# A change to a kernel

A Trainium2 kernel in raw Bass. Each change is traced through the code before it is run; then its result is given, and at the end why.

## The inputs

From the reference program:

~~~python
D_MODEL = 1024
BATCH = 1
SEQ = 256
DEPTH = 2
GRID_W = 64
CTX_LEN = 256
D_MIX = 1024
HEAD_DIM = 64
EPS = 1e-6
A_GROUPS = 4
A_WIDTH = A_GROUPS * HEAD_DIM
CHUNK = 128
B_HEADS = 8
B_KV_HEADS = 2
B_GROUP = B_HEADS // B_KV_HEADS
B_WIDTH = B_HEADS * HEAD_DIM
B_KV_WIDTH = B_KV_HEADS * HEAD_DIM
Q_BLOCK = 128
ATTN_SCALE = HEAD_DIM ** -0.5
ROPE_THETA = 10000.0
HALF_ROT = HEAD_DIM // 2
ROPE_FREQS = HALF_ROT // 2
C_HEADS = 4
C_WIDTH = C_HEADS * HEAD_DIM
M_CHUNK = 128
F_BIAS_LO = 3.0
F_BIAS_HI = 6.0
SPLIT_SIZES = (A_WIDTH, A_WIDTH, A_WIDTH,
               B_WIDTH, B_KV_WIDTH, B_KV_WIDTH, B_WIDTH,
               C_WIDTH, C_WIDTH, C_WIDTH, C_WIDTH, C_WIDTH, 4 * C_HEADS)
D_IN = 3 * A_WIDTH + 2 * B_WIDTH + 2 * B_KV_WIDTH + 5 * C_WIDTH + 4 * C_HEADS
N_MIXERS = 4
N_HEADS = D_MODEL // HEAD_DIM
RMS_EPS = 1e-6
NEG_INF = -1e30
ATTN_QBLOCK = 128
MOBA_BLOCK = 256
MOBA_TOPK = 3
MOBA_QCHUNK = 32
MLA_HEADS = N_HEADS
MLA_Q_LORA = 3 * D_MODEL // 8
def setup_inputs(seed=0):
    out = dict(first_inputs(seed))
    for name, value in second_inputs(seed + 1).items():
        if name != "x":
            out[name + "_2"] = value
    return out
def setup_inputs(seed=0):
    import zlib
    import numpy as np
    out = dict(_drawn_inputs(seed))
    spreads = {}
    factors = {'b_ada': 4.994,
     'g_norm': 6.622,
     'b_s': 8.0,
     'g_q': 8.0,
     'g_k': 8.0,
     'g_head': 8.0,
     'norm_mix_2': 5.507,
     'norm_final_2': 2.846,
     'b_q_norm_2': 8.0,
     'b_kv_norm_2': 8.0,
     'ffn_conv_b_2': 3.706}
    for name, (base, spread) in spreads.items():
        noise = np.random.default_rng([zlib.crc32(name.encode()), seed]).standard_normal(out[name].shape)
        drawn = base * np.exp(spread * noise) if base else spread * noise
        out[name] = jnp.asarray(drawn.astype(out[name].dtype))
    for name, factor in factors.items():
        out[name] = (out[name] * factor).astype(out[name].dtype)
    return out
~~~

## The kernel

This version passes the check below. Parts that the changes do not touch are left out, as marked.

~~~python
from contextlib import ExitStack
import numpy as np
import concourse.bass as bass
from concourse import mybir
F32 = mybir.dt.float32
F32R = mybir.dt.float32r
ALU = mybir.AluOpType
ACT = mybir.ActivationFunctionType
AXX = mybir.AxisListType.X
P = 128
D = 1024
KD = D // P
SEQ, CTX = 256, 256
T = SEQ + CTX
# ... lines 15 to 35 left out
NVEC = _vec_layout()
CON = {}
# ... lines 38 to 47 left out
def shape_constants():
    c = np.zeros((P, NCON), np.float32)
    def put(name, a, rows=slice(0, P)):
        lo, hi = CON[name]
# ... lines 52 to 61 left out
    used = (gate_row | max_row)[:, None]
# ... lines 63 to 93 left out
ADA, IN, OUT, QKV, WO_A, LAT, UQ, UKV, WO_B, FFN_ORDER = 12, 13, 4, 12, 4, 3, 3, 2, 4, 33
def ffn_order():
    order = [("gate", 0), ("up", 0)]
    for c in range(NF):
        if c + 1 < NF:
            order += [("gate", c + 1), ("up", c + 1)]
        order.append(("down", c))
    return order
IN_BLOCK = {"au": 0, "av": 1, "az": 2, "bq0": 3, "bq1": 4, "bkv": 5, "bz0": 6, "bz1": 7, "cq": 8, "ck": 9, "cv": 10,
            "co": 11, "cz": 12}
IN_NAMES = (("ck", "bkv", "cv", "bq0", "bq1", "cq", "au", "av", "az", "bz0", "bz1", "cz", "co"),
            ("ck", "bkv", "cv", "bq0", "bq1", "cq", "au", "av", "az", "bz0", "bz1", "cz", "co"))
# ... lines 106 to 111 stand in the diff
class Signals:
    def __init__(self, nc, ctx, known):
        self.nc, self.ctx, self.known = nc, ctx, known
        self.sems, self.value, self.reached, self.raiser = {}, {}, {}, {}
        self.seen, self.alias = {}, {}
    def sem(self, kind):
        if kind not in self.sems:
            self.sems[kind] = self.ctx.enter_context(self.nc.semaphore(kind))
            self.value[kind] = 0
        return self.sems[kind]
    def raises(self, key, by=1):
        sem = self.sem(key[0])
        self.value[key[0]] += by
        assert key not in self.reached, key
        self.reached[key] = self.value[key[0]]
        return sem, by
    def when(self, key):
        return self.sem(key[0]), 1 if self.known is None else self.known[key]
    def due(self, eng, *keys):
        points = []
        for key in keys:
            while not isinstance(key, list) and key in self.alias:
                key = self.alias[key]
            if isinstance(key, list):
                points += self.due(eng, *key)
            elif key is not None:
                sem, value = self.when(key)
                who = (str(eng.engine), key[0])
                if self.seen.get(who, 0) < value:
                    self.seen[who] = value
                    points.append((sem, value))
        return points
class Use:
    def __init__(self, mem, name, n, fill, free, before):
        self.mem, self.empty = mem, before
        kind = name.rstrip("0123456789")
        self.full = (f"{kind}_filled_by_{fill}", name, n)
        self.read = {who: (f"{kind}_read_by_{who}", name, n) for who in free}
        self.freed = list(self.read.values())
class Buffer:
    def __init__(self, name, mem):
        self.name, self.mem, self.n, self.before = name, mem, 0, []
    def take(self, fill, free):
        u = Use(self.mem, self.name, self.n, fill, free, self.before)
        self.n += 1
        self.before = u.freed
        return u
class Ring:
    def __init__(self, name, mems):
        self.buffers, self.n = [Buffer(f"{name}{i}", m) for i, m in enumerate(mems)], 0
    def take(self, fill, free=("dve",)):
        self.n += 1
        return self.buffers[(self.n - 1) % len(self.buffers)].take(fill, free)
    def last_reads(self):
        return [k for b in self.buffers for k in b.before]
class Stage:
    def __init__(self, name):
        self.name = name
        self.pe = self.act = self.dve = self.pool = None
class Piece:
    pass
def program(nc, known, stream, vecs, con, x_in, gate_w, gate_b, b_s, w_s, out):
    with ExitStack() as ctx:
        sg = Signals(nc, ctx, known)
        raises, when, due, alias = sg.raises, sg.when, sg.due, sg.alias
        kdup_read, gm_mixed = [None], {}
        def sb(name, shape, dt=F32):
            return ctx.enter_context(nc.sbuf_tensor(name, shape, dt))
        X = sb("X", [P, KD, T])
        OPH, OPL = sb("OPH", [P, KD, T], F32R), sb("OPL", [P, KD, T], F32R)
        RAW, SPLIT, TILES = 3, 2, 8
        raw = [sb(f"raw{i}", [P, CHUNK]) for i in range(RAW)]
        whi = [sb(f"whi{i}", [P, CHUNK], F32R) for i in range(SPLIT)]
        wlo = [sb(f"wlo{i}", [P, CHUNK], F32R) for i in range(SPLIT)]
        C = sb("C", [P, NCON])
        V = sb("V", [P, NVEC])
        PROJ = sb("PROJ", [P, 21 * T])
        VB = sb("VB", [P, TT, P])
        VA = sb("VA", [P, TT, C_HEADS, HD + 1])
# ... lines 191 to 197 stand in the diff
        BS = sb("BS", [P, 2, 2, P])
        WST = sb("WST", [P, 4, P])
        MOD = sb("MOD", [P, 2, 24, 2])
        GAIN = sb("GAIN", [P, 2, 2, KD])
        COND = sb("COND", [P, 2 * KD + 30])
# ... lines 203 to 220 left out
        def con_(name):
            return C[:, CON[name][0]:CON[name][1]]
# ... lines 223 to 235 left out
        ident = con_("ident")
        QB, KB, CQ, CK, AU, AZ, BZ, CZ, CO = 0, 4, 5, 7, 9, 11, 13, 17, 19
        twin = [ctx.enter_context(nc.psum_tensor(f"bank{2 * i}", [P, 2, 512], F32)) for i in range(4)]
        banks = Ring("bank", [twin[i // 2][:, i % 2] for i in range(8)]).buffers
# ... lines 240 to 246 left out
        PBANK, ORBANK = ring_of(banks[0:2]), ring_of(banks[6:8])
# ... lines 248 to 257 left out
        def take(n, split=True, at=None):
# ... lines 259 to 297 left out
        def split_lo(dve, upto):
            while done["lo"] < min(upto, len(split_list)):
# ... lines 300 to 305 left out
                for h in range(2):
# ... lines 307 to 309 left out
                    nc.vector.tensor_tensor(c.w[1][:, part], c.raw[:, part], c.w[0][:, part].bitcast(F32),
                                                 ALU.subtract).then_inc(*raises(c.lo[h]))
# ... lines 312 to 316 left out
        def tick(who):
            return raises((f"{who}_step", sg.value.get(f"{who}_step", 0) + 1))
        def ticked(who):
            return sg.sem(f"{who}_step"), sg.value[f"{who}_step"]
# ... lines 321 to 325 left out
        class AdaPair:
            def __init__(self, l, i, cs, room):
                self.l, self.i, self.cs, self.room = l, i, cs, room
                for c in cs:
                    c.used = ("ada_chunk_used", c.i)
            def take(self, ring, copied_by="dve"):
                self.row, self.turned = ring.take("pe", (copied_by,)), ring.take("pe", ("dve",))
            def multiply(self, e, n):
# ... lines 334 to 341 left out
                mm.then_inc(*raises(c.used))
# ... lines 343 to 377 left out
            def __init__(self, pairs, ring, after):
                self.pairs, self.ring, self.steps = pairs, ring, 2 * len(pairs) + 1
                self.after = after
# ... lines 381 to 540 left out
        def norm(name, src, nk, n, width, ready, gain, shift=None, dst=0, op_free=None, in_place=False,
                 gain_ready=None):
# ... lines 543 to 632 left out
            def __init__(self, name, src, nk, reader=("act",)):
                self.name, self.src, self.nk = name, src, nk
                self.sq = [tile.take("act", ("pe",)) for _ in range(nk)]
                self.tot = ABANK.take("pe", reader)
                self.full = ("square_sum", name)
                self.sq[-1].freed[:] = [self.full]
# ... lines 639 to 652 left out
        def inverse_root(e, name, out, src, scale, ready, read):
# ... lines 654 to 660 left out
            nc.scalar.activation(out, out, ACT.Exp, scale=-0.5).then_inc(*raises(("factor_made", name)))
        def scaled_operand(name, src, nk, gain, ready, op_free, lo, dst=0, summed=None, gain_ready=None):
# ... lines 663 to 699 left out
        class SplitOperand:
            def __init__(self, name, blocks, n, ready, op_free):
                self.name, self.blocks, self.n, self.ready, self.op_free = name, blocks, n, ready, op_free
# ... lines 703 to 712 left out
            def block(self, k):
                return [("y_hi_made", self.name, k), ("y_lo_made", self.name, k)]
        class Job:
# ... lines 716 to 722 stand in the diff
            for j in jobs:
                j.u = (j.ring or bank or GBANK).take("pe", (j.who,))
                for part in j.parts:
                    if part[0] is not None:
                        part[0].used = j.u.full
            mine = [c for j in jobs for c, *_ in j.parts if c is not None]
            first = mine[0]
            def fill_bank(e, j):
                for point in due(e, j.u.empty):
                    e.wait_ge(*point)
                for n, (c, o, nk, pair) in enumerate(j.parts):
# ... lines 734 to 740 stand in the diff
                    if n == 0 and j.after_first is not None:
                        j.after_first(e)
# ... lines 743 to 791 left out
        def cols(c, k, lo, n, width=256):
# ... lines 793 to 795 left out
        def fm_jobs(c, n, who, evict, first_token=0, order=range(KD)):
# ... lines 797 to 803 left out
        def tm_parts(c, lo, n, tts, at=0, first_token=0):
            return [(c, lambda m, i=i: m[:, at + i * n:at + (i + 1) * n], KD,
                     lambda k, tt=tt: (op(k, first_token + tt * P, P), cols(c, k, lo, n))) for i, tt in enumerate(tts)]
        def fill(who, e, t, ins_out, ins_in, u):
            for point in due(e, t.empty):
                e.wait_ge(*point)
            copy_out(who, ins_out, ins_in).then_inc(*raises(t.full))
        def copy_out(who, ins_out, ins_in, func=ACT.Copy, scale=1.0):
            if who == "act":
                return nc.scalar.activation(ins_out, ins_in, func, scale=scale)
            return nc.vector.tensor_copy(ins_out, ins_in)
        def projections(l, op_block, chunks_in):
# ... lines 816 to 818 left out
            def to(at, who, func=ACT.Copy, tokens=n):
                def evict(e, u, t, view):
                    dst = proj(at, 2)[:, :, 0:tokens] if t is None else proj(at + t)[:, 0, :]
                    copy_out(who, dst, view, func).then_inc(*raises(u.read[who]))
# ... lines 823 to 922 left out
        class HeadNorms:
            def __init__(self, l, pr, last_scored):
                self.l, self.last_scored, self.ring = l, last_scored, BESIDE
                n = T if l == 0 else SEQ
                self.blocks = {"k": (KB, T, vec("g_qk", 2 * l + 1), pr.keys)}
                for b in range(4):
                    self.blocks[b] = (QB + b, n, vec("g_qk", 2 * l), pr.q[b])
                self.t, self.tot, self.k_ready, self.q_ready = {}, {}, [], {}
# ... lines 931 to 938 left out
            def scale(self, b):
                l, (at, m, g, ready), st = self.l, self.blocks[b], stage(f"qk{self.l}_scale")
                t, tot = self.t[b], self.ring.take("pe", ("act",))
                def pe(e):
                    for point in due(e, t.full, tot.empty, ("constants_loaded",)):
                        e.wait_ge(*point)
                    nc.tensor.matmul(tot.mem[:, 0:m], con_("blk"), t.mem[:, 0:m], start=True, stop=True).then_inc(
# ... lines 946 to 963 left out
            def rotate_keys(self):
# ... lines 965 to 968 left out
                def pe(e):
                    kn = proj(KB)[:, 0, :]
                    for kv in range(2):
# ... lines 972 to 976 left out
                        nc.tensor.matmul(plain[kv].mem[:], con_("dup")[:, half], kn, start=True, stop=True).then_inc(
                            *raises(plain[kv].full))
                def dve(e):
                    for kv in range(2):
# ... lines 981 to 983 left out
                        nc.vector.tensor_tensor(tv, turned[kv].mem[:, 0:SEQ], con_("sin1"), ALU.mult).then_inc(
# ... lines 985 to 987 left out
                        nc.vector.tensor_copy(KDUP[:, kv, SEQ:T], plain[kv].mem[:, SEQ:T]).then_inc(*tick("dve"))
# ... lines 989 to 995 left out
            def rotate(self, b):
# ... lines 997 to 1000 left out
                def pe(e):
                    for point in due(e, ("head_scaled", l, b), turned.empty):
                        e.wait_ge(*point)
                    nc.tensor.matmul(turned.mem[:, 0:SEQ], con_("rot16"), x, start=True, stop=True).then_inc(
                        *raises(turned.full))
                def dve(e):
                    for point in due(e, turned.full):
                        e.wait_ge(*point)
                    nc.vector.tensor_tensor(t.mem[:, 0:SEQ], turned.mem[:, 0:SEQ], con_("sin1"), ALU.mult).then_inc(
                        *raises(turned.read["dve"]))
                    nc.vector.tensor_tensor(x, x, con_("cos1"), ALU.mult).then_inc(*tick("dve"))
                    for point in due(e, turned.freed):
                        e.wait_ge(*point)
                    e.wait_ge(*ticked("dve"))
# ... lines 1015 to 1036 stand in the diff
                return self.O[k].freed
            def pe_step(self, e, n):
                what, p = n
                if what == "score":
                    for point in due(e, self.ready(p), [u.empty for u in self.S[p]]):
                        e.wait_ge(*point)
                    pairs_ = [[part(p, r) for r in range(2)] for part in self.parts]
                    for i, heads in enumerate(pairs_):
                        for b in range(2):
# ... lines 1046 to 1055 stand in the diff
                            e.wait_ge(*point)
                        for b in range(3):
                            mm = nc.tensor.transpose(self.T[p][r].mem[:, b * P:(b + 1) * P],
                                                     self.E[p][r].mem[:, b * P:(b + 1) * P], ident)
                        mm.then_inc(*raises(self.T[p][r].full))
                if what == "weigh":
                    for point in due(e, self.full[p], self.O[p].empty, self.v_ready(p)):
                        e.wait_ge(*point)
                    for at, kb, col in ((0, 0, 0), (P, 0, P), (2 * P, 1, P)):
                        for r in range(2):
                            rows = slice(64 * r, 64 * r + 64)
                            mm = nc.tensor.matmul(self.O[p].mem[rows, col:col + P], self.v(kb, 2 * p + r),
                                                  self.E[p][r].mem[:, at:at + P], start=at < 2 * P, stop=at != P,
                                                  skip_group_check=True)
                    mm.then_inc(*raises(self.E[p][1].read["pe"]))
            def step(self, e, who, n):
                (self.act_step if who == "act" else self.dve_step)(e, *n)
            def dve_step(self, e, what, p):
                if what == "max":
                    for point in due(e, [u.full for u in self.S[p]]):
# ... lines 1076 to 1083 stand in the diff
                if what == "norm":
                    for point in due(e, self.S[p][1].read["act"]):
                        e.wait_ge(*point)
# ... lines 1087 to 1090 left out
                if what == "out":
# ... lines 1092 to 1094 left out
                    nc.vector.tensor_tensor(OPL[:, p, self.lo:self.lo + SEQ], o.mem[:, 0:SEQ],
                                            OPH[:, p, self.lo:self.lo + SEQ].bitcast(F32), ALU.subtract).then_inc(
                        *raises(o.read["dve"]))
            def act_step(self, e, what, p):
# ... lines 1099 to 1109 left out
                if what == "out":
                    o = self.O[p]
                    for point in due(e, self.E[p][1].read["pe"]):
                        e.wait_ge(*point)
# ... lines 1114 to 1125 stand in the diff
                    for point in due(e, ("sum_inverted", self.name, p)):
                        e.wait_ge(*point)
                    for r in range(2):
                        for b, (at, n) in enumerate(((0, P), (P, SEQ))):
                            x, i = self.E[p][r].mem[:, at:at + n], 2 * b + r
                            nc.gpsimd.tensor_tensor(x, x, STAT[:, p, 1, i:i + 1].broadcast_to([P, n]), ALU.mult).then_inc(
                                *raises(("p_normed", self.name, p, r) if b else ("p_part_normed", self.name, p, r)))
        class HeadPairs:
            def __init__(self, name, blocks, ready, lag, scores):
                self.name, self.blocks, self.ready, self.lag = name, blocks, ready, lag
                self.rings = scores
                self.n = len(blocks)
                self.steps, self.units = self.n + lag + 3, self.n
                self.S, self.E, self.T, self.O, self.full = [], [], [], [], []
# ... lines 1140 to 1155 left out
            def scores(self, e, j):
# ... lines 1157 to 1159 left out
                for r, h, rows in self.heads(j):
                    nc.tensor.matmul(self.S[j][r].mem[:, 0:nkb * P], proj(QB + p)[rows, 0, c0:c0 + P],
                                     KDUP[rows, h // 4, kb0 * P:(kb0 + nkb) * P], start=True,
                                     stop=True).then_inc(*raises(self.S[j][r].full))
            def turn(self, e, j):
                p, c0, kb0, nkb = self.blocks[j]
                for r in range(2):
# ... lines 1167 to 1171 left out
                    mm.then_inc(*raises(self.T[j][r].full))
            def weigh(self, e, j):
# ... lines 1174 to 1181 left out
                mm.then_inc(*raises(self.E[j][1].read["pe"]))
# ... lines 1183 to 1224 left out
            def take_turned(self, e, who, j):
# ... lines 1226 to 1229 left out
                copy_out(who, self.E[j][r].mem[:, 0:n], self.T[j][r].mem[:, 0:n]).then_inc(*raises(self.full[j][r]))
# ... lines 1231 to 1276 left out
            def __init__(self, l, pr, ws_key):
                self.l, self.pr, self.ws_key = l, pr, ws_key
                self.ring = BESIDE if l == 0 else OPAIR
                self.ntt = TT if l == 0 else SEQ // P
                self.nh, self.n = self.ntt // 2, self.ntt * P
                self.mean, self.var = RS[:, 0, 0:4 * self.ntt], RS[:, 1, 0:4 * self.ntt]
                self.groups = AV[:, 0:self.ntt].rearrange("p t g d -> p (t g) d")
# ... lines 1284 to 1369 left out
        class Recurrent:
            def __init__(self, l, pr):
                self.l, self.pr = l, pr
                self.ntt = TT if l == 0 else SEQ // P
                self.units = {}
# ... lines 1375 to 1684 left out
            def finish(self, tt):
                st, l, u = stage(f"chunk{self.l}_finish"), self.l, self.units[tt]
                A = [banks[2 + r].take("pe", ("dve",)) for r in range(2)]
# ... lines 1688 to 1747 left out
            def __init__(self, l, pr, last):
                self.l, self.pr, self.last = l, pr, last
                self.ring = BESIDE if l == 0 else ring_of(banks[4:6])
                self.ntt = TT if l == 0 else SEQ // P
                self.n, self.ng = self.ntt * P, 2 * self.ntt
                self.r = LF[:, 0].rearrange("p d t h -> p (d t h)")[:, 0:2 * self.ng]
                self.h = [proj(CQ + j)[:, 0, 0:self.n] for j in range(2)]
# ... lines 1755 to 1852 left out
            def __init__(self, product):
                self.product = product
# ... lines 1855 to 1866 left out
        class Jobs:
            def __init__(self, product):
                self.product = product
            def take_step(self, n):
                pass
            def pe_step(self, e, n):
                what, i = n
                if what == "fill":
                    self.product.fill_bank(e, self.product.jobs[i])
            def step(self, e, who, n):
                what, i = n
                if what == who:
                    self.product.empty_bank(e, who, self.product.jobs[i])
            def pool_step(self, e, n):
                pass
# ... lines 1882 to 1927 left out
        def rotate(name, n_groups, group, nb, lhsT, cos, sin, ready, tables_ready=None):
# ... lines 1929 to 1971 left out
        def ffn(l, ready, op_free, lo, hidden):
# ... lines 1973 to 2009 left out
            def narrow(e, c, ch):
# ... lines 2011 to 2021 left out
                mm.then_inc(*raises(ch.used))
# ... lines 2023 to 2112 left out
        def mla_latent(op_block, lo):
            jobs = []
            for i, c in zip((2, 1, 0), take(LAT)):
# ... lines 2116 to 2119 left out
                jobs += fm_jobs(c, SEQ, "act", evict, lo)
            s = product("mla_latent", jobs, op_block)
            s.pe = s.act = s.dve = None
            return s
# ... lines 2124 to 2130 stand in the diff
                for a in range(0, nb, 2):
                    m = min(2, nb - a)
                    parts = [(c, lambda m, j=j: m[:, j * SEQ:(j + 1) * SEQ], 3,
                              lambda k, b=a + j, c=c, nb=nb: (cols(c, k, P * b, P, P * nb), op(k, 0, SEQ)))
                             for j in range(m)]
                    def evict(e, u, at=at, m=m):
                        for point in due(e, factor_ready):
                            e.wait_ge(*point)
                        nc.vector.scalar_tensor_tensor(
                            QN[:, at:at + m, :], u.mem[:, 0:m * SEQ].rearrange("p (a b) -> p a b", b=SEQ), 96 ** -0.5,
                            factor(3).unsqueeze(1).broadcast_to([P, m, SEQ]), ALU.mult,
# ... lines 2142 to 2151 stand in the diff
                parts = [(c, lambda m, j=j: m[:, j * SEQ:(j + 1) * SEQ], 2,
                          lambda k, b=a + j: (cols(c, k, b * P, P, 1024), op(3 + k, 0, SEQ))) for j in range(2)]
                def evict(e, u, a=a):
                    for point in due(e, factor_ready):
                        e.wait_ge(*point)
                    rr = factor(2).unsqueeze(1).broadcast_to([P, 2, SEQ])
# ... lines 2158 to 2167 stand in the diff
                for tt in range(2):
                    parts = [(c, lambda m: m[:], 2, lambda k, tt=tt, half=half: (
                        op(3 + k, tt * P, P), cols(c, k, 512 * half, 512, 1024)))]
                    def evict_v(e, u, tt=tt, half=half):
                        for point in due(e, columns_ready):
                            e.wait_ge(*point)
# ... lines 2174 to 2182 stand in the diff
            t = tile.take("dve", ("dve",))
            kr = lat(5)
            def pe(e):
                for point in due(e, ready, bank.empty):
                    e.wait_ge(*point)
                nc.tensor.matmul(bank.mem[:, 0:SEQ], con_("rot16"), kr, start=True, stop=True).then_inc(
                    *raises(bank.full))
            def dve(e):
                for point in due(e, bank.full, t.empty):
                    e.wait_ge(*point)
                nc.vector.tensor_tensor(t.mem[:, 0:SEQ], bank.mem[:, 0:SEQ], con_("sinm"), ALU.mult).then_inc(
                    *raises(bank.read["dve"]))
                nc.vector.tensor_tensor(kr, kr, con_("cosm"), ALU.mult).then_inc(*tick("dve"))
                for point in due(e, bank.freed):
                    e.wait_ge(*point)
                e.wait_ge(*ticked("dve"))
# ... lines 2199 to 2201 left out
                nc.vector.tensor_tensor(kr, kr, factor(0), ALU.mult).then_inc(*raises(("shared_key_given",)))
# ... lines 2203 to 2215 left out
        for l in range(2):
# ... lines 2217 to 2232 left out
            job = pr.given
            if l == 0:
# ... lines 2235 to 2263 left out
                order, fill_ = (2, 3, 0, 1), ["au_0", "au_1", "av_0", "av_1", "az_0", "az_1", "bz_0", "bz_1", "bz_2",
# ... lines 2265 to 2387 left out
            wo = w_out_product(l, wo_chunks, sp.block, gate_made[l].made())
# ... lines 2389 to 2392 left out
        def plain_norm(name, gains, k0, ready, op_free, in_place=False):
            return norm(name, x_block, KD, SEQ, D, ready, lambda v, k: vec(gains, k0 + k), op_free=op_free,
                        in_place=in_place)
        low, high = 0, SEQ
        class Extra:
            def __init__(self, pes, acts, dves):
                self.pes, self.acts, self.dves, self.steps = pes, acts, dves, 1000
# ... lines 2400 to 2444 left out
        qkv.jobs[0].after_first = lambda e: sum1.add(e, range(6, KD))
# ... lines 2446 to 2448 left out
        def mix0_dve(e):
# ... lines 2450 to 2453 left out
            nc.vector.tensor_tensor(factor(2), con_("cos2"), factor(1), ALU.mult).then_inc(*raises(("moba_cos",)))
            nc.vector.tensor_tensor(factor(3), con_("sin2"), factor(1), ALU.mult).then_inc(*raises(("moba_sin",)))
        qkv.jobs[2].after_first = lambda e: turn_factor("moba", fbank, factor(1), e, ("mix0_factor",))
        mix0 = Extra({0: lambda e: sum2.add(e, range(KD))},
                     {0: mix0_act}, {0: mix0_dve, 1: lambda e: take_columns("moba", fbank, 0, e)})
        rt = rotate("moba_rotate", 8, lambda i: qkv.qk[:, 2 * i:2 * i + 2, :], 2, con_("rot32"), factor(2), factor(3),
                    lambda i: qkv.pair[i], [("moba_cos",), ("moba_sin",)])
        rows = lambda r: slice(64 * r, 64 * r + 64)
# ... lines 2462 to 2468 stand in the diff
        F, A, V_ = (lambda name, what=what: [(qkv_jobs, (what, qkv.at[name]))] for what in ("fill", "act", "dve"))
        Ra, Rb = (lambda i, what=what: [(rt, (what, i))] for what in ("turn", "add"))
        s_, n_, t_, w_ = (lambda p, names=names: [(at, (what, p)) for what in names] for names in
                          (("score", "max", "exp"), ("norm",), ("turn", "turned"), ("weigh", "out")))
        W = lambda i, ks: [(beside, (i, ks))]
        plan = [F("q0"), A("q0"), V_("q0"), F("k0"), A("k0"), [(mix0, 0)], V_("k0"), [(mix0, 1)],
# ... lines 2475 to 2487 left out
        ff = ffn(0, wo.block, qkv.used, high, low)
        sumx = SquareSum("norm_mix1", x_block, KD, ("act", "dve"))
        op1 = scaled_operand("norm_mix1", x_block, KD, lambda k: vec("norm_mix", KD + k), ff.block, ff.operand_used,
                             high, summed=sumx)
        normalised_stage("norm_mix1", op1, sumx, lambda e: None, lambda e: None)
        la = mla_latent(op1.block, high)
        la.jobs[0].after_first = lambda e: sumx.add(e, range(6, KD))
# ... lines 2495 to 2497 left out
        opkv = scaled_operand("kv_norm", lambda k: lat(3 + k), 2, lambda k: vec("kv_norm", k),
                              lambda k: lat_ready(3 + k), ff.used, low, dst=3)
        opq = scaled_operand("q_norm", lat, 3, lambda k: vec("q_norm", k), lat_ready, ff.used, low)
        la.jobs[2].after_first = lambda e: sumkv.add(e, range(2))
# ... lines 2502 to 2533 left out
        KV, KVF, KVC, QO, QF, KEY, X1 = range(7)
        mix1 = Extra({KVC: lambda e: turn_factor("mla", fbank2, factor(2), e, ("factor_made", "kv_norm")),
                      QF: lambda e: sumq.add(e, range(3)), KEY: key.pe},
                     {X1: mix1_act, KV: kv_act, KVF: latent_act(sumkv, factor(2)), QO: q_act,
                      QF: latent_act(sumq, factor(3))},
# ... lines 2539 to 2552 stand in the diff
                                                                                 64 * (p % 2) + 32 * r + 32)
# ... lines 2554 to 2587 stand in the diff
        @block.sync
        def _(sp):
            sp.dma_start(V[:], vecs).then_inc(*raises(("vecs_loaded",), 16))
            lo_, hi_ = CON["ident"][0], CON["cond_rows"][1]
# ... lines 2592 to 2617 left out
        def _(pe):
# ... lines 2619 to 2622 left out
        def _(act):
# ... lines 2624 to 2627 left out
        def _(dve):
# ... lines 2629 to 2632 left out
        def _(pool):
# ... lines 2634 to 2719 left out
~~~

## The check

Each version is built for the chip and then run in the instruction-level simulator with its race detector on. The run must end, and the outputs must be finite and agree with the reference within bounds. A version can fail by a data race, a semaphore race, a deadlock, NaN or inf, wrong values, a read of memory that it has not written, or a refusal by the build. The simulator fills memory that was never written with NaN and refuses most reads of bytes that still belong to an earlier tile. The race detector takes semaphore waits and drains, with what follows from them, as order. Queue order serves between TensorE's matmuls and transposes, except in the row-tile case below; on another engine it does not order a compute instruction's write after an earlier compute instruction's read, whatever the distance. It also counts as data races, when nothing orders them, two engines on one PSUM bank and 32-partition quadrant, reads included; two matmuls from different row tiles of one tiling mode into one bank and quadrant; and two Pool instructions in which different Q7 cores both read or both write the same 16 partitions, the cores being counted from each operand's start partition. A wait on an engine's compute instruction covers its earlier compute instructions. Most reads of SBUF or PSUM bytes last written under another tensor's name are refused, padding included.

## Change 1, to the kernel above

~~~diff
--- before.py
+++ after.py
@@ -106,6 +106,7 @@
 HEAD_ORDER = (0, 2, 1, 3)
 N_CHUNKS = 2 * (ADA + IN + OUT) + QKV + WO_A + LAT + UQ + UKV + WO_B + 2 * FFN_ORDER
 UQ_JOBS = ((("r0", "n0"), ("n1", "r1"), ("n2",)), (("n3", "r2"), ("n4", "n5"), ("r3",)), (("n6", "n7"),))
+MLA_ORDER = ("K0", "K1", "Q0", "Q1", "K2", "K3", "Q2", "V0", "V1", "Q3", "Q4", "V2", "V3", "Q5", "Q6")
 UQ_BLOCKS = tuple(sum(len(job) for job in names) for names in UQ_JOBS)
 LAG = 2
 Y_ORDER = (0, 1, 6, 7, 2, 3, 4, 5)
@@ -191,7 +192,8 @@
         KTM = sb("KTM", [P, TT, C_HEADS, HD])
         AV = sb("AV", [P, TT, 4, HD])
         KDUP = sb("KDUP", [P, 2, T])
-        TILE = [sb(f"TILE{i}", [P, 512]) for i in range(TILES)]
+        TWIN = [sb(f"TILE{2 * i}", [P, 2, 512]) for i in range(TILES // 2)]
+        TILE = [TWIN[i // 2][:, i % 2] for i in range(TILES)]
         GWF = PROJ[:, 10240:10496].rearrange("p (l k n) -> p l k n", l=2, n=16)
         GWH, GWL = sb("GWH", [P, 2, KD, 16], F32R), sb("GWL", [P, 2, KD, 16], F32R)
         GB = sb("GB", [P, 2, 16])
@@ -716,7 +718,7 @@
             def __init__(self, parts, who, evict, turn=None):
                 self.parts, self.who, self.evict, self.turn = parts, who, evict, turn
                 self.after_first = None
-                self.ring = None
+                self.ring = self.op_block = None
         def product(name, jobs, op_block, bank=None):
             s = stage(name)
             s.limit = None
@@ -734,7 +736,7 @@
                     for point in due(e, [("gate_w_hi",), ("gate_w_lo",)] if c is None else c.lo):
                         e.wait_ge(*point)
                     for k in range(nk):
-                        for point in due(e, op_block(k)):
+                        for point in due(e, (j.op_block or op_block)(k)):
                             e.wait_ge(*point)
                         w, x = pair(k)
                         mm = products(o(j.u.mem), w, x, k == 0, k == nk - 1)
@@ -1015,22 +1017,22 @@
                     nc.vector.tensor_tensor(x, x, t.mem[:, 0:SEQ], ALU.add).then_inc(*raises(t.read["dve"]))
                 st.pe, st.dve = pe, dve
         class CausalPairs:
-            def __init__(self, name, parts, v, ready, v_ready, turned_by, lo):
+            def __init__(self, name, parts, v, ready, v_ready, turned_by, masked_by, lo):
                 self.name, self.parts, self.v, self.ready, self.v_ready = name, parts, v, ready, v_ready
-                self.turned_by, self.lo = turned_by, lo
+                self.turned_by, self.masked_by, self.lo = turned_by, masked_by, lo
                 self.S, self.E, self.T, self.O, self.full = {}, {}, {}, {}, {}
                 self.twin = twin[1]
             def take_step(self, n):
                 what, p = n
                 if what == "score":
                     self.S[p] = [b.take("pe", ("act",)) for b in banks[2:4]]
-                    self.E[p] = [tile.take("act", ("pe",)) for _ in range(2)]
+                    self.E[p] = [b.take("act", ("pe",)) for b in tile.buffers[2 * (p % 4):2 * (p % 4) + 2]]
                     self.E[p][0].freed[:] = [self.E[p][1].read["pe"]]
                 if what == "turn":
-                    self.T[p] = [b.take("pe", (who,)) for b, who in zip(banks[4:6], self.turned_by)]
-                    self.full[p] = [(f"turned_by_{who}", self.name, p, r) for r, who in enumerate(self.turned_by)]
+                    self.T[p] = [b.take("pe", (self.turned_by,)) for b in banks[4:6]]
+                    self.full[p] = [(f"turned_by_{self.turned_by}", self.name, p)]
                     for r in range(2):
-                        self.T[p][r].freed[:] = [self.full[p][r]]
+                        self.T[p][r].freed[:] = self.full[p]
                 if what == "weigh":
                     self.O[p] = ORBANK.take("pe", ("act", "dve"))
             def block(self, k):
@@ -1046,10 +1048,16 @@
                             at, n = (0, P) if b == 0 else (P, SEQ)
                             for r, (q, k) in enumerate(heads):
                                 mm = nc.tensor.matmul(self.S[p][r].mem[:, at:at + n], q[:, b * P:(b + 1) * P], k[:, 0:n],
-                                                      start=i == 0 and b == 0, stop=i == len(pairs_) - 1,
+                                                      start=i == 0 and b == 0,
+                                                      stop=i == len(pairs_) - 1 and self.masked_by == "dve",
                                                       skip_group_check=True)
-                                if i == len(pairs_) - 1 and b:
+                                if i == len(pairs_) - 1 and b and self.masked_by == "dve":
                                     mm.then_inc(*raises(self.S[p][r].full))
+                    if self.masked_by == "pe":
+                        for r in range(2):
+                            own = self.S[p][r].mem.rearrange("p (a b) -> p a b", b=2 * P)[:, :, 0:P]
+                            nc.tensor.matmul(own, ident, con_("low").unsqueeze(1).broadcast_to([P, 2, P]), start=False,
+                                             stop=True, skip_group_check=True).then_inc(*raises(self.S[p][r].full))
                 if what == "turn":
                     for r in range(2):
                         for point in due(e, ("p_normed", self.name, p, r), self.T[p][r].empty):
@@ -1076,8 +1084,9 @@
                         e.wait_ge(*point)
                     own = self.twin[:, :, :].rearrange("p r (a b) -> p r a b", b=2 * P)[:, :, :, 0:P]
                     low = con_("low").unsqueeze(1).unsqueeze(1).broadcast_to([P, 2, 2, P])
-                    nc.vector.tensor_tensor(own, own, low, ALU.add).then_inc(*tick("dve"))
-                    e.wait_ge(*ticked("dve"))
+                    if self.masked_by == "dve":
+                        nc.vector.tensor_tensor(own, own, low, ALU.add).then_inc(*tick("dve"))
+                        e.wait_ge(*ticked("dve"))
                     for b, (at, n) in enumerate(((0, P), (P, SEQ))):
                         nc.vector.tensor_reduce(STAT[:, p, 0, 2 * b:2 * b + 2], self.twin[:, :, at:at + n], AXX, ALU.max,
                                                 negate=True).then_inc(*raises(("neg_max", self.name, p, b)))
@@ -1114,12 +1123,10 @@
                     nc.scalar.activation(OPH[:, p, self.lo:self.lo + SEQ], o.mem[:, 0:SEQ], ACT.Copy).then_inc(
                         *raises(o.read["act"]))
             def take_turned(self, e, who, p):
-                for r in range(2):
-                    if self.turned_by[r] == who:
-                        for point in due(e, self.T[p][r].full):
-                            e.wait_ge(*point)
-                        copy_out(who, self.E[p][r].mem[:, 0:3 * P], self.T[p][r].mem[:, 0:3 * P]).then_inc(
-                            *raises(self.full[p][r]))
+                if self.turned_by == who:
+                    for point in due(e, [t.full for t in self.T[p]]):
+                        e.wait_ge(*point)
+                    copy_out(who, TWIN[p % 4][:, :, 0:3 * P], twin[2][:, :, 0:3 * P]).then_inc(*raises(*self.full[p]))
             def pool_step(self, e, n):
                 what, p = n
                 if what == "norm":
@@ -2124,7 +2131,7 @@
         QN = PROJ[:, 0:3072].rearrange("p (a n) -> p a n", n=SEQ)
         KN = PROJ[:, 4096:6144].rearrange("p (a n) -> p a n", n=SEQ)
         V3 = PROJ[:, 8192:10240].rearrange("p (t n) -> p t n", t=2)
-        def mla_q(which, op_block, factor_ready):
+        def mla_q(which, factor_ready):
             jobs, at = [], sum(UQ_BLOCKS[:which.start])
             nbs = UQ_BLOCKS[which]
             for c, nb in zip(take(len(nbs)), nbs):
@@ -2142,10 +2149,8 @@
                             ALU.mult).then_inc(*raises(u.read["dve"]))
                     jobs.append(Job(parts, "dve", evict))
                     at += m
-            s = product(f"mla_q{which.start}", jobs, op_block, PBANK)
-            s.pe = s.act = s.dve = None
-            return s
-        def mla_k(op_block, factor_ready):
+            return jobs
+        def mla_k(factor_ready):
             c, = take(1)
             jobs = []
             for a in range(0, 8, 2):
@@ -2158,10 +2163,8 @@
                     nc.vector.tensor_tensor(KN[:, a:a + 2], u.mem[:].rearrange("p (a b) -> p a b", b=SEQ), rr,
                                             ALU.mult).then_inc(*raises(u.read["dve"]))
                 jobs.append(Job(parts, "dve", evict))
-            s = product("mla_k", jobs, op_block, PBANK)
-            s.pe = s.act = s.dve = None
-            return s
-        def mla_v(op_block, columns_ready):
+            return jobs
+        def mla_v(columns_ready):
             c, = take(1)
             jobs = []
             for half in range(2):
@@ -2174,9 +2177,7 @@
                         nc.scalar.activation(V3[:, tt, 512 * half:512 * half + 512], u.mem[:], ACT.Copy,
                                              scale=FCOL[:, 2 + tt:3 + tt]).then_inc(*raises(u.read["act"]))
                     jobs.append(Job(parts, "act", evict_v))
-            s = product("mla_v", jobs, op_block, PBANK)
-            s.pe = s.act = s.dve = None
-            return s
+            return jobs
         def mla_shared_key(ready, factor_ready):
             s = Piece()
             bank = ABANK.take("pe", ("dve",))
@@ -2462,7 +2463,7 @@
         at = CausalPairs("moba", [lambda p, r: (qkv.qk[rows(r), p, :], qkv.qk[rows(r), 8 + p, :])],
                          lambda b, h: qkv.v[:, b, h * HD:(h + 1) * HD],
                          lambda p: [rt.ready[p // 2], rt.ready[4 + p // 2]], lambda p: qkv.v_ready[p // 2],
-                         ("act", "act"), low)
+                         "act", "dve", low)
         moba = stage("moba")
         wo = added("moba_out", take(WO_A), at.block, low)
         wo.begun, beside, qkv_jobs = 2, Parts(wo), Jobs(qkv)
@@ -2539,14 +2540,20 @@
                      {X1: mix1_dve, KV: opkv.dve, KVF: latent_dve(sumkv, factor(2)),
                       KVC: lambda e: take_columns("mla", fbank2, 2, e), QO: opq.dve,
                       QF: latent_dve(sumq, factor(3)), KEY: key.dve})
-        mk = mla_k(opkv.block, [("factor_made", "kv_norm")])
-        mqa = mla_q(slice(0, 1), opq.block, [("factor_made", "q_norm")])
-        mv = mla_v(opkv.block, [("mla_columns",)])
-        mqb = mla_q(slice(1, 3), opq.block, [("factor_made", "q_norm")])
+        mk = mla_k([("factor_made", "kv_norm")])
+        mq = mla_q(slice(0, 1), [("factor_made", "q_norm")])
+        mv = mla_v([("mla_columns",)])
+        mq += mla_q(slice(1, 3), [("factor_made", "q_norm")])
+        for j in mk + mv:
+            j.op_block = opkv.block
+        kind = {"K": mk, "Q": mq, "V": mv}
+        order = [kind[name[0]][int(name[1])] for name in MLA_ORDER]
+        mj = product("mla_jobs", order, opq.block, PBANK)
+        mj.pe = mj.act = mj.dve = None
         alias[("mla_columns",)] = fbank2.read["dve"]
         job_of = {name: i for i, name in enumerate(n for names in UQ_JOBS for n in names)}
         block_of = {name: i for i, name in enumerate(n for names in UQ_JOBS for job in names for n in job)}
-        given = {n: (mqa.jobs + mqb.jobs)[i].u.freed for job, i in job_of.items() for n in job}
+        given = {n: mq[i].u.freed for job, i in job_of.items() for n in job}
         rq = rotate("mla_rotate", 4, lambda i: QN[:, block_of[f"r{i}"]:block_of[f"r{i}"] + 1, :], 1, con_("rot16"),
                     con_("cosm"), con_("sinm"), lambda i: given[f"r{i}"])
         rows, few_rows = lambda r: slice(64 * r, 64 * r + 64), lambda p, r: slice(64 * (p % 2) + 32 * r,
@@ -2554,34 +2561,34 @@
         at = CausalPairs("mla", [lambda p, r: (QN[rows(r), block_of[f"n{p}"], :], KN[rows(r), p, :]),
                                  lambda p, r: (QN[few_rows(p, r), block_of[f"r{p // 2}"], :], lat(5)[few_rows(p, r)])],
                          lambda b, h: V3[:, b, h * HD:(h + 1) * HD],
-                         lambda p: [given[f"n{p}"], rq.ready[p // 2], mk.jobs[p // 2].u.freed, ("shared_key_given",)],
-                         lambda p: [mv.jobs[2 * (p // 4) + t].u.freed for t in range(2)], ("act", "act"), high)
+                         lambda p: [given[f"n{p}"], rq.ready[p // 2], mk[p // 2].u.freed, ("shared_key_given",)],
+                         lambda p: [mv[2 * (p // 4) + t].u.freed for t in range(2)], "dve", "pe", high)
         mla = stage("mla")
         wo = added("mla_out", take(WO_B), at.block, high)
         wo.begun, beside = 2, Parts(wo)
-        Lj, Kj, Vj, Qa, Qb = (Jobs(what) for what in (la, mk, mv, mqa, mqb))
         full = lambda what, i: [(what, ("fill", i)), (what, ("act", i)), (what, ("dve", i))]
-        J = lambda i: full(Qa, i) if i < 3 else full(Qb, i - 3)
+        L, (J, K, V_) = (lambda i: full(Jobs(la), i)), (
+            lambda i, name=name: full(Jobs(mj), MLA_ORDER.index(f"{name}{i}")) for name in "QKV")
         Ra, Rb = (lambda i, what=what: [(rq, (what, i))] for what in ("turn", "add"))
         M = lambda i: [(mix1, i)]
         sc, mx, ex, n_, tu, tk, we, ou = (lambda p, what=what: [(at, (what, p))] for what in (
             "score", "max", "exp", "norm", "turn", "turned", "weigh", "out"))
         W = lambda i, ks: [(beside, (i, ks))]
-        plan = [full(Lj, 0), M(X1), full(Lj, 1), M(KV), M(KVF), full(Lj, 2), M(QO), full(Kj, 0), M(KVC), full(Kj, 1),
-                M(KEY), full(Kj, 2), M(QF), full(Kj, 3), J(0), Ra(0), J(1), Ra(1), Rb(0),
-                sc(0), mx(0), J(2), full(Vj, 0), Rb(1), full(Vj, 1), ex(0), n_(0),
-                sc(1), mx(1), full(Vj, 2), full(Vj, 3), ex(1), n_(1),
-                sc(2), mx(2), tu(0), tk(0), J(3), Ra(2), we(0), ex(2), n_(2),
-                sc(3), mx(3), tu(1), tk(1), ou(0), J(4), we(1), Rb(2), ex(3), n_(3),
-                sc(4), mx(4), tu(2), tk(2), ou(1), J(5), Ra(3), we(2), ex(4), n_(4),
-                sc(5), mx(5), tu(3), tk(3), ou(2), J(6), we(3), Rb(3), ex(5), n_(5),
+        plan = [L(0), M(X1), L(1), M(KV), M(KVF), L(2), M(QO), K(0), M(KVC), M(KEY), K(1),
+                M(QF), J(0), Ra(0), Rb(0),
+                sc(0), mx(0), J(1), K(2), Ra(1), K(3), ex(0), n_(0), Rb(1),
+                sc(1), mx(1), J(2), V_(0), V_(1), ex(1), n_(1),
+                sc(2), mx(2), tu(0), tk(0), J(3), Ra(2), we(0), ex(2), n_(2), Rb(2),
+                sc(3), mx(3), tu(1), tk(1), ou(0), J(4), V_(2), we(1), ex(3), n_(3),
+                sc(4), mx(4), tu(2), tk(2), ou(1), V_(3), J(5), Ra(3), we(2), ex(4), n_(4), Rb(3),
+                sc(5), mx(5), tu(3), tk(3), ou(2), J(6), we(3), ex(5), n_(5),
                 sc(6), mx(6), tu(4), tk(4), ou(3), W(0, range(0, 3)), we(4), ex(6), n_(6),
                 sc(7), mx(7), tu(5), tk(5), ou(4), W(0, range(3, 5)), we(5), ex(7), n_(7),
                 tu(6), tk(6), ou(5), W(1, range(0, 3)), W(0, range(5, 6)), we(6), ou(6), W(1, range(3, 4)), tu(7), tk(7),
                 W(0, range(6, 7)), we(7), ou(7), W(0, range(7, 8)), W(0, None), W(1, range(4, 8)), W(1, None)]
         plan = [item for items in plan for item in items]
         in_turn(mla, plan, la)
-        ff = ffn(1, wo.block, mqb.used, low, high)
+        ff = ffn(1, wo.block, mj.used, low, high)
         last = plain_norm("last_norm", "norm_final", 0, ff.block, None, in_place=True)
         assert len(chunks) == N_CHUNKS, len(chunks)
         block = ctx.enter_context(nc.Block())
~~~

### Trace

**Step 1, hunks in order.**
- `MLA_ORDER`: 15 job names.
- `TWIN`: four [P,2,512] tensors, with `TILE` as views of them.
- `Job.op_block`: an optional operand gate for one job, used in `fill_bank`.
- `CausalPairs`: `masked_by` is new, `turned_by` becomes one engine, and E uses fixed tile pairs `2*(p%4)`. T uses banks 4 and 5 with one `full` key per p.
- Score: an optional PE mask matmul into banks 2 and 3. Max: the DVE mask becomes conditional.
- `take_turned`: one copy for both heads.
- `mla_q/k/v` return job lists, and one product `mj` holds them in `MLA_ORDER` on PBANK.
- moba gets `"act","dve"`; mla gets `"dve","pe"`. The mla plan is reordered, and ffn takes `mj.used`.

**Step 2, tile names and size.** Four tensors of 2×512 fp32 replace eight of 512 fp32, which is 16 KiB per partition both times. `TILE[i] = TWIN[i // 2][:, i % 2]` gives [P,512] views under one tensor name for both heads. Writers (Act exp, Pool norm, the copy) and readers (PE) all reach bytes of that tensor, so no read falls under a foreign name.

**Step 3, mask geometry.** Does the matmul add the mask to the right columns? Scores lie at 0:128 for query block 0 and at 128:384 for block 1. `rearrange("p (a b) -> p a b", b=2 * P)[:, :, 0:P]` gives columns 0:128 and 256:384, the two diagonal blocks, as the DVE view did. The output is `ident.T @ low = low`, with 256 columns in one bank. Both operands are fp32 in SBUF, and the step-0 moving dimension is only read.

**Step 4, accumulation.** For head r, part 0 with b=0 has `start=True` and clears the bank's bits. Part 0 with b=1 overwrites 128:384, where the bits are clear. Part 1 adds, and the mask adds where bits are set. The Trainium skill's PSUM page says a matmul without the first flag accumulates where the bit is set, and that the last flag has no effect. Columns 128:256 now have no stop, so on that rule their value is unchanged.

**Step 5, row tiles.** Scores use 64-row tiles and then 32-row tiles in the same bank. The mask uses all 128 rows, a third tiling mode. The check names different row tiles of one mode, and none of the score matmuls beside the mask in the bank shares its mode. In head 1 the old 64-row and 32-row pair used disjoint rows; the mask spans every row group.

**Step 6, full signals.** With `"pe"`, `S[p][r].full` is raised once, by the mask matmul; with `"dve"`, by the last score matmul under the added condition. No key is raised twice. Does PE see `low` loaded? DVE read it in moba's max after its load. PE then waited through `neg_max`, exp and `p_normed` on work that followed. The order is transitive.

**Step 7, removed DVE wait.** The `ticked("dve")` wait goes for mla only. The reduce then reads PSUM written by PE, gated by `due(e, [u.full for u in self.S[p]])`. Its STAT bytes were last used in moba, a whole phase earlier behind cross-engine waits. Printed readers of DVE results wait by key, such as `given[...]` and `rq.ready`.

**Step 8, merged copy.** `due(e, [t.full for t in self.T[p]])` covers both banks. The copy moves `twin[2][:, :, 0:3 * P]`, banks 4 and 5, [P,2,384], into `TWIN[p % 4]`, the pair E[p] holds. Each transpose read its E before `T.full`, so the overwrite is ordered. `raises(*self.full[p])` unpacks one key; weigh waits on the same list, and `T.freed` names it too. DVE and Act may both read PSUM and write SBUF.

**Step 9, job order against banks.** PBANK has two banks taken in product order: K0 b0, K1 b1, Q0 b0, Q1 b1, K2 b0, K3 b1, Q2 b0, V0 b1, and so on to Q6 b0. The plan fills K0,K1,J0,J1,K2,K3,J2,V0,V1,J3,J4,V2,V3,J5,J6, which is identical.

**Step 10, weight chunks.** Chunks are still taken as k, q0, v, q1, q2. Two split buffers hold k and q0 until K3 and Q2. Then v and q1 are live together, and q2 follows V3 in v's slot. `part[0].used` ends on the last job of each chunk in order, so the release is right. One question stays: if DVE splits v while evicting Q0, it would wait on K3, which needs Q1's bank emptied by DVE. The lines that time the splits (743 to 791) are left out.

**Step 11, score inputs.** sc(0) needs Q0, Rb(0), K0 and the key, all earlier. sc(2) needs Q2, Rb(1) and K1. sc(4) needs Q4, Rb(2) and K2. sc(7) needs Q6, Rb(3) and K3. we(0) needs V0 and V1; we(4) needs V2 and V3. All come earlier in the plan.

**Step 12, fixed tile pairs.** E[p] now skips the ring counter. E[4] waits for we(0), placed before ex(4); E[7] waits for we(3), before ex(7). Could another tile user be caught between? `Buffer.take` keeps `before`, so any mixed order is race-free, but it could block. If mla's rotate took a ring tile at each turn, Ra(1) on a tile of pair 0 would wait for we(0), which needs tk(0) later on DVE. Where rotate keeps its product is in lines 1929 to 1971, left out. The printed users, the key and the square sums, finish before sc(0).

**Step 13, Python.** `mk + mv` get `opkv.block`; the rest use `opq.block`. The generator binds `name=name`, and `MLA_ORDER.index` finds each job. `mq[i]` follows the job order of `UQ_JOBS`.

**Step 14, weighing.** No printed line shows a fault. The riskiest new access is the joint DVE copy over an E pair, closed by `due(e, [t.full for t in self.T[p]])`. What remains is a possible deadlock through rotate's scratch tile or the split timing, both unseen. The forecast is a pass, with deadlock as the main alternative.

Verdict before the run: it passes the check (chance of passing: 64 in 100).

### Result

The version passed the check.

## Why change 1 passed

A near version deadlocked:

~~~text
DeadlockException: Deadlock detected!
simulate(): machine quiescent with 19 timeline(s) still parked — deadlock:
  core 0 I-10316: parked on SemWait { wait: SyncWait { sync_type: semaphore, id: 129, ant_name: Some("bank_read_by_dve"), wait_mode: sem_ge_imm, wait_value: Some(201), wait_reg: None }, receive_overhead_ns: 8 }
  core 0 I-12759: parked on SemWait { wait: SyncWait { sync_type: semaphore, id: 121, ant_name: Some("bank_filled_by_pe"), wait_mode: sem_ge_imm, wait_value: Some(338), wait_reg: None }, receive_overhead_ns: 11 }
[cut]
~~~

From that version to this one (the hunks that bear on the fault; 5 others are left out):

~~~diff
--- before.py
+++ after.py
@@ -107,4 +107,5 @@
 N_CHUNKS = 2 * (ADA + IN + OUT) + QKV + WO_A + LAT + UQ + UKV + WO_B + 2 * FFN_ORDER
 UQ_JOBS = ((("r0", "n0"), ("n1", "r1"), ("n2",)), (("n3", "r2"), ("n4", "n5"), ("r3",)), (("n6", "n7"),))
+MLA_ORDER = ("K0", "K1", "Q0", "Q1", "K2", "K3", "Q2", "V0", "V1", "Q3", "Q4", "V2", "V3", "Q5", "Q6")
 UQ_BLOCKS = tuple(sum(len(job) for job in names) for names in UQ_JOBS)
 LAG = 2
@@ -2149,8 +2150,6 @@
                     jobs.append(Job(parts, "dve", evict))
                     at += m
-            s = product(f"mla_q{which.start}", jobs, op_block, PBANK)
-            s.pe = s.act = s.dve = None
-            return s
-        def mla_k(op_block, factor_ready):
+            return jobs
+        def mla_k(factor_ready):
             c, = take(1)
             jobs = []
@@ -2165,8 +2164,6 @@
                                             ALU.mult).then_inc(*raises(u.read["dve"]))
                 jobs.append(Job(parts, "dve", evict))
-            s = product("mla_k", jobs, op_block, PBANK)
-            s.pe = s.act = s.dve = None
-            return s
-        def mla_v(op_block, columns_ready):
+            return jobs
+        def mla_v(columns_ready):
             c, = take(1)
             jobs = []
@@ -2181,7 +2178,5 @@
                                              scale=FCOL[:, 2 + tt:3 + tt]).then_inc(*raises(u.read["act"]))
                     jobs.append(Job(parts, "act", evict_v))
-            s = product("mla_v", jobs, op_block, PBANK)
-            s.pe = s.act = s.dve = None
-            return s
+            return jobs
         def mla_shared_key(ready, factor_ready):
             s = Piece()
@@ -2546,12 +2541,18 @@
                       KVC: lambda e: take_columns("mla", fbank2, 2, e), QO: opq.dve,
                       QF: latent_dve(sumq, factor(3)), KEY: key.dve})
-        mk = mla_k(opkv.block, [("factor_made", "kv_norm")])
-        mqa = mla_q(slice(0, 1), opq.block, [("factor_made", "q_norm")])
-        mv = mla_v(opkv.block, [("mla_columns",)])
-        mqb = mla_q(slice(1, 3), opq.block, [("factor_made", "q_norm")])
+        mk = mla_k([("factor_made", "kv_norm")])
+        mq = mla_q(slice(0, 1), [("factor_made", "q_norm")])
+        mv = mla_v([("mla_columns",)])
+        mq += mla_q(slice(1, 3), [("factor_made", "q_norm")])
+        for j in mk + mv:
+            j.op_block = opkv.block
+        kind = {"K": mk, "Q": mq, "V": mv}
+        order = [kind[name[0]][int(name[1])] for name in MLA_ORDER]
+        mj = product("mla_jobs", order, opq.block, PBANK)
+        mj.pe = mj.act = mj.dve = None
         alias[("mla_columns",)] = fbank2.read["dve"]
         job_of = {name: i for i, name in enumerate(n for names in UQ_JOBS for n in names)}
         block_of = {name: i for i, name in enumerate(n for names in UQ_JOBS for job in names for n in job)}
-        given = {n: (mqa.jobs + mqb.jobs)[i].u.freed for job, i in job_of.items() for n in job}
+        given = {n: mq[i].u.freed for job, i in job_of.items() for n in job}
         rq = rotate("mla_rotate", 4, lambda i: QN[:, block_of[f"r{i}"]:block_of[f"r{i}"] + 1, :], 1, con_("rot16"),
                     con_("cosm"), con_("sinm"), lambda i: given[f"r{i}"])
@@ -2574,11 +2575,11 @@
             "score", "max", "exp", "norm", "turn", "turned", "weigh", "out"))
         W = lambda i, ks: [(beside, (i, ks))]
-        plan = [full(Lj, 0), M(X1), full(Lj, 1), M(KV), M(KVF), full(Lj, 2), M(QO), full(Kj, 0), M(KVC), J(0), M(KEY),
-                M(QF), full(Kj, 1), Ra(0), Rb(0),
-                sc(0), mx(0), J(1), full(Kj, 2), Ra(1), full(Kj, 3), ex(0), n_(0), Rb(1),
-                sc(1), mx(1), J(2), full(Vj, 0), full(Vj, 1), ex(1), n_(1),
+        plan = [L(0), M(X1), L(1), M(KV), M(KVF), L(2), M(QO), K(0), M(KVC), M(KEY), K(1),
+                M(QF), J(0), Ra(0), Rb(0),
+                sc(0), mx(0), J(1), K(2), Ra(1), K(3), ex(0), n_(0), Rb(1),
+                sc(1), mx(1), J(2), V_(0), V_(1), ex(1), n_(1),
                 sc(2), mx(2), tu(0), tk(0), J(3), Ra(2), we(0), ex(2), n_(2), Rb(2),
-                sc(3), mx(3), tu(1), tk(1), ou(0), J(4), full(Vj, 2), we(1), ex(3), n_(3),
-                sc(4), mx(4), tu(2), tk(2), ou(1), full(Vj, 3), J(5), Ra(3), we(2), ex(4), n_(4), Rb(3),
+                sc(3), mx(3), tu(1), tk(1), ou(0), J(4), V_(2), we(1), ex(3), n_(3),
+                sc(4), mx(4), tu(2), tk(2), ou(1), V_(3), J(5), Ra(3), we(2), ex(4), n_(4), Rb(3),
                 sc(5), mx(5), tu(3), tk(3), ou(2), J(6), we(3), ex(5), n_(5),
                 sc(6), mx(6), tu(4), tk(4), ou(3), W(0, range(0, 3)), we(4), ex(6), n_(6),
~~~

The place most likely to break is the order in which PBANK's two banks are taken against the order in which the plan fills them. `Ring.take` deals banks when `product` runs, and `Buffer.take` makes each use wait for the previous use's readers, so PE's fill order on a bank must be the take order. This rule comes from the code.

Here `MLA_ORDER` is the order of the one product `mj`, and the plan fills the same sequence: K0 K1 Q0 Q1 K2 K3 Q2 V0 V1 Q3 Q4 V2 V3 Q5 Q6.

The near version built four products, so the takes ran K0–K3, Q0–Q2, V0–V3, Q3–Q6. Bank 0 then went K0, K2, Q0, and Q0's `empty` was K2's DVE read. Its plan put `J(0)` before `full(Kj, 1)` and `full(Kj, 2)`, so PE would wait for the eviction of a job it had not yet filled. `J(3)` before `full(Vj, 2)` repeats this: Q3 followed V2 on bank 1.

The message fits: one instruction is parked on `bank_read_by_dve`, another on `bank_filled_by_pe`. Likely the second is a reader of Q0's own fill or of a later one; the message does not name the jobs.

On a chip. No chip run of this version is shown, and a pass in the simulator leaves that open.

The trace in hindsight. Step 9 decided it: it lists takes and fills and finds them identical, and a recount agrees. It does not say that unequal orders deadlock, though step 12 notes such blocking for tiles.

Step 5 is false: "In head 1 the old 64-row and 32-row pair used disjoint rows". `rows(1)` is 64:128 and `few_rows(p, 1)` is 32:64 for even p but 96:128 for odd p, so they overlap there.

The split timing in step 10 and rotate's scratch tile in step 12 rest on left-out lines. The run settles that neither deadlocks in the simulator; why is not printed.

To carry over. When a plan interleaves jobs that share a ring of banks dealt at construction, list the take order and the fill order per bank and check that no fill waits on a read of a job the plan fills later.
